# A change to a kernel

A Trainium2 kernel in raw Bass. Each change is traced through the code before it is run; then its result is given, and at the end why.

## The inputs

From the reference program:

~~~python
D_MODEL = 1024
BATCH = 1
SEQ = 512
DEPTH = 2
DEC_BATCH = 8
DEC_SEQ = 1
PAST_LEN = 4096
PAGE_SIZE = 128
N_MIXERS = 2
N_RET_LAYERS = (DEPTH + N_MIXERS - 1) // N_MIXERS
N_GDN_LAYERS = DEPTH // N_MIXERS
RET_HEADS = 4
RET_DK = D_MODEL // RET_HEADS
RET_DV = 2 * RET_DK
RET_IN = 2 * RET_HEADS * RET_DK + 2 * RET_HEADS * RET_DV
RET_CHUNK = 64
ROPE_BASE = 10000.0
GDN_HEADS = 8
GDN_DK = 128
GDN_DV = 128
GDN_QKV = GDN_HEADS * (2 * GDN_DK + GDN_DV)
GDN_IN = GDN_QKV + GDN_HEADS * GDN_DV + 2 * GDN_HEADS
CONV_W = 4
GDN_CHUNK = 64
D_FF = 2816
EPS = 1e-6
kernel_name = 'retention_gdn_macaron_decode_step'
_drawn_inputs = setup_inputs
def setup_inputs(seed: int = 0) -> dict:
    key = jax.random.key(seed)
    ks = jax.random.split(key, 17)
    f32 = jnp.float32
    def nrm(k, shape, scale):
        return jax.random.normal(k, shape, f32) * scale
    x_prompt = nrm(ks[0], (BATCH, SEQ, D_MODEL), 1.0)
    x_sample = nrm(ks[1], (DEC_BATCH, DEC_SEQ, D_MODEL), 1.0)
    state_ret = nrm(ks[2], (N_RET_LAYERS, DEC_BATCH, RET_HEADS, RET_DK, RET_DV), 1.0)
    state_gdn = nrm(ks[3], (N_GDN_LAYERS, DEC_BATCH, GDN_HEADS, GDN_DK, GDN_DV), 0.5)
    state_gdn_conv = nrm(ks[4], (N_GDN_LAYERS, DEC_BATCH, CONV_W - 1, GDN_QKV), 1.0)
    norm_g = 1.0 + nrm(ks[5], (DEPTH, 3, D_MODEL), 0.05)
    ffn_gu = nrm(ks[6], (DEPTH, 2, D_MODEL, 2 * D_FF), D_MODEL ** -0.5)
    ffn_down = nrm(ks[7], (DEPTH, 2, D_FF, D_MODEL), D_FF ** -0.5)
    ret_w_in = nrm(ks[8], (N_RET_LAYERS, D_MODEL, RET_IN), D_MODEL ** -0.5)
    ret_w_out = nrm(ks[9], (N_RET_LAYERS, RET_HEADS * RET_DV, D_MODEL), (RET_HEADS * RET_DV) ** -0.5)
    gdn_w_in = nrm(ks[10], (N_GDN_LAYERS, D_MODEL, GDN_IN), D_MODEL ** -0.5)
    gdn_conv_w = nrm(ks[11], (N_GDN_LAYERS, CONV_W, GDN_QKV), CONV_W ** -0.5)
    gdn_a_log = jnp.log(jax.random.uniform(ks[12], (N_GDN_LAYERS, GDN_HEADS), f32, 1.0, 16.0))
    dt = jnp.exp(jax.random.uniform(ks[13], (N_GDN_LAYERS, GDN_HEADS), f32, math.log(1e-3), math.log(1e-1)))
    gdn_dt_bias = dt + jnp.log(-jnp.expm1(-dt))
    gdn_norm_w = 1.0 + nrm(ks[14], (N_GDN_LAYERS, GDN_DV), 0.05)
    gdn_w_out = nrm(ks[15], (N_GDN_LAYERS, GDN_HEADS * GDN_DV, D_MODEL), (GDN_HEADS * GDN_DV) ** -0.5)
    final_g = 1.0 + nrm(ks[16], (D_MODEL,), 0.05)
    return {'x_prompt': x_prompt, 'x_sample': x_sample, 'state_ret': state_ret, 'state_gdn': state_gdn,
            'state_gdn_conv': state_gdn_conv, 'norm_g': norm_g, 'ffn_gu': ffn_gu, 'ffn_down': ffn_down,
            'ret_w_in': ret_w_in, 'ret_w_out': ret_w_out, 'gdn_w_in': gdn_w_in, 'gdn_conv_w': gdn_conv_w,
            'gdn_a_log': gdn_a_log, 'gdn_dt_bias': gdn_dt_bias, 'gdn_norm_w': gdn_norm_w,
            'gdn_w_out': gdn_w_out, 'final_g': final_g}
def setup_inputs(seed=0):
    import zlib
    import numpy as np
    out = dict(_drawn_inputs(seed))
    spreads = {}
    factors = {'gdn_norm_w': 2.707}
    for name, (base, spread) in spreads.items():
        noise = np.random.default_rng([zlib.crc32(name.encode()), seed]).standard_normal(out[name].shape)
        drawn = base * np.exp(spread * noise) if base else spread * noise
        out[name] = __import__('jax').numpy.asarray(drawn.astype(out[name].dtype))
    for name, factor in factors.items():
        out[name] = (out[name] * factor).astype(out[name].dtype)
    return out
~~~

## The kernel

This version passes the check below. Parts that the changes do not touch are left out, as marked.

~~~python
from contextlib import ExitStack
import concourse.bass as bass
from concourse import mybir
F32 = mybir.dt.float32
F32R = mybir.dt.float32r
ALU = mybir.AluOpType
ACT = mybir.ActivationFunctionType
P = 128
D, SEQ, DEC = 1024, 512, 8
KT = D // P
NTOK = SEQ + DEC
HALF = NTOK // 2
FF = 2816
FT = FF // P
EPS = 1e-6
SLOT = 16 * P
RH, RK, RV = 4, 256, 512
# ... lines 18 to 24 stand in the diff
    def __call__(self, name, turn):
        return turn * len(self.names) + self.names.index(name) + 1
    def did(self, name):
        assert self.names[self.seen % len(self.names)] == name, (name, self.names[self.seen % len(self.names)])
# ... lines 29 to 49 left out
def pairs(before, level, late, samples=None, early={}, norm={}):
    out = []
    for p in range(2):
        both = (2 * p, 2 * p + 1)
        extra = lambda at_: norm.get(at_, "").split() if p or at_[-2:] in (".0", ".1") else []
# ... lines 55 to 86 left out
GDN_T = Steps(" ".join([
# ... lines 88 to 90 left out
    pairs((["0 br kt vt kk", "0 qk mt", "1 br kt vt kk", "0 t1 a1", "1 qk mt"],
           ["0 qk mt", "1 br kt vt kk", "0 t1 a1", "1 qk mt"]), ["b t", "a"], ["u wk", "w o s"],
          early={3: (0,), 5: (2,)}, samples={1: ("r", (), ""), 2: ("", (0, 1), "wr"), 3: ("", (1,), "os"), 4: ("", (2, 3), "wr"), 5: ("", (3,), "os")},
          norm={"s.0": "kk.2 br.2", "w.1": "kt.2", "s.1": "vt.2", "a1.2": each(4, "nnA"), "last level": each(4, "nbA"), "w.2": "hu0", "s.2": "hu1", "w.3": "hu2"}),
    "hu3 hu4", each(4, "nnB"), "hu5 hu6 hu7", each(4, "nbB")]))
GDN_V = Steps(" ".join([
    "uz s0", each(10, "ux", "ca", "cb", "cc", "cd"), "ri rh rl ux10 dq0 ca10 cb10 cc10 cd10 dq1 ux11 dq2 ca11 cb11 cc11 cd11",
    "dq3 dq4 dq5 dq6 dq7",
    pairs((["0 dd n2 L l0 m0 pt qd", "1 dd n2 L l0 m0", "0 a1", "1 pt qd"],
# ... lines 100 to 102 left out
          norm={"W.1": "dd.2 n2.2", "a1.2": "ssA", "level4": "rnA", "level5": "rhA rlA", "last level": "yA0 yA1", "level6": "yzA0 yzA1 loA0 loA1",
                "S.2": "xa0", "W.3": "xa1", "S.3": "xa2"}),
    "xa3 xa4 rnB rhB rlB xa5 xa6 yB0 yzB0 yB1 yzB1 xa7 loB0 yB2 yzB2 loB1 yB3 yzB3 loB2 loB3"]))
GDN_A = Steps(" ".join([
    "ctc", each(4, "si", "sq"), "si4 cse0 sq4 si5 sq5 si6 sq6 si7 sq7 si8 cse1 si9 rt si10 si11 cse2",
    pairs((["0 eb kb d1 kd vb d2 mt", "1 eb kb", "0 t1", "1 d1 kd vb d2 mt"],
           ["0 kb d1 kd vb d2 mt", "1 eb kb", "0 t1", "1 d1 kd vb d2 mt"]), ["b t"], ["u wk", "oc"],
          norm={"oc.0": "eb.2", "d2.2": each(4, "sqA"), "level2": "rtA", "level4": "sz", "wk.2": "hiA0 hiA1"}),
# ... lines 111 to 113 left out
class Phase:
    def __init__(self, kind, slots, units, cols, norm, index):
        self.per_slot, self.per_unit = max(slots, units) // slots, max(slots, units) // units
        self.kind, self.slots, self.units, self.cols, self.norm, self.index = kind, slots, units, cols, norm, index
    def slot_done(self, k):
        return self.part0 + self.per_slot * (k - self.slot0 + 1)
    def unit_done(self, u):
        return self.part0 + self.per_unit * (u - self.unit0 + 1)
def plan():
# ... lines 123 to 135 left out
    for n, ph in enumerate(phases):
        ph.slot0, ph.unit0, ph.part0 = slot, unit, part
        slot, unit = slot + ph.slots, unit + ph.units
        part += max(ph.slots, ph.units)
        ph.next_cols = phases[n + 1].cols if n + 1 < len(phases) else 0
    return phases
def rolled(eng, n, body, peel_first=False):
    start = 0
    if peel_first:
        body(0, n == 1)
        start = 1
    if n - 1 > start:
        with eng.Fori(start, n - 1) as i:
            body(i, False)
    if n - 1 >= start:
        body(n - 1, True)
def build(nc, a, outs):
    with ExitStack() as ctx:
        def sb(name, shape, dt=F32, stack=ctx):
            return stack.enter_context(nc.sbuf_tensor(name, shape, dt))
# ... lines 156 to 161 stand in the diff
        wh = sb("wh", [P, 2, SLOT], F32R)
        wl = sb("wl", [P, 2, SLOT], F32R)
        ident = sb("ident", [P, P])
        ones = sb("ones", [P, P])
        gains = sb("gains", [P, 56])
        gain_rows = sb("gain_rows", [56, P])
        eps = sb("eps", [P, 1])
        ssq = sb("ssq", [P, NTOK])
        sq = sb("sq", [P, 2, NTOK])
        rinv = sb("rinv", [P, NTOK])
        ps = ctx.enter_context(nc.psum_tensor("ps", [P, 8, 512], F32))
# ... lines 173 to 180 left out
        acc_free = sem("acc_free")
        x_high = sem("x_high")
        x_sq = sem("x_sq")
        x_low = sem("x_low")
        x_ssq = sem("x_ssq")
        ssq_sum = sem("ssq_sum")
        ssq_root = sem("ssq_root")
        ssq_inv = sem("ssq_inv")
# ... lines 189 to 197 left out
        act_held, pool_held = sem("act_held"), sem("pool_held")
# ... lines 199 to 212 left out
        g_stored = [sem(f"g_stored{n}") for n in range(RING)]
        gs_stored = sem("gs_stored")
        eps_set = sem("eps_set")
# ... lines 216 to 221 stand in the diff
            return ap.rearrange("p (h o) -> p h o", o=1).broadcast_to([P, ap.shape[1], P])
        def every(ap):
            return ap.rearrange("p (o n) -> p o n", o=1).broadcast_to([P, GG, P])
# ... lines 225 to 234 left out
        def by_head(bank, n=P):
            return ps[:, bank, 0:GG * n].rearrange("p (h n) -> p h n", h=GG)
        with ExitStack() as st:
            xin = sb("xin", [P, 4, D], stack=st)
            xin_s = sb("xin_s", [DEC, D], stack=st)
        with ExitStack() as st:
# ... lines 241 to 268 left out
        with ExitStack() as st:
# ... lines 270 to 304 left out
            with ExitStack() as sc:
# ... lines 306 to 313 left out
            with ExitStack() as sc:
                names = "d1 d2 eb kb kd vb m mt t1 la lb u".split()
# ... lines 316 to 320 left out
        def weighed(b):
            return (sq[:, 0, 0:RV], sq[:, 1, 0:RV], ssq[:, 0:RV], spare[:] if b < RING else osum[:])[b % RING]
        def value_bank(b):
            return b if b < RING else 4 + b % 2
        wt = ssq[:, 0:GG * DEC].rearrange("p (h b) -> p h b", h=GG)
        dg = [sq[:, n, 0:GG * P].rearrange("p (h n) -> p h n", h=GG) for n in range(2)]
        ut, negup, biglo = (gcon[:, n * P:(n + 1) * P] for n in range(3))
# ... lines 328 to 337 stand in the diff
            hl = sb("hl", [P, FT, NTOK], F32R, stack=st)
        block = ctx.enter_context(nc.Block())
        @block.sync
        def _(sp):
            sp.dma_start(ident[:], a["c_ident"]).then_inc(consts, 16)
            sp.dma_start(gain_rows[0:48, :], a["norm_g"].rearrange("l n (t p) -> (l n t) p", p=P)).then_inc(consts, 16)
            sp.dma_start(gain_rows[48:56, :], a["final_g"].rearrange("(t p) -> t p", p=P)).then_inc(consts, 16)
            sp.dma_start(xin[:], a["x_prompt"].rearrange("b (c p) d -> p (b c) d", p=P)).then_inc(x_landed, 16)
            sp.dma_start(xin_s[:], a["x_sample"].rearrange("b s d -> (b s) d")).then_inc(x_landed, 16)
            def tiles(s, t0, n, cols=P):
                return raw[:, s, t0 * P:t0 * P + n * cols].rearrange("p (t c) -> p t c", c=cols)
            def ret_body(ph, h):
# ... lines 350 to 353 left out
                for j in range(RET_SLOTS):
                    s, k = j % 2, ph.slot0 + RET_SLOTS * h + j
                    sp.wait_ge(w_low, k - 1)
                    if j < 6:
                        for t in (0, 4):
                            sp.dma_start(tiles(s, 2 * t, 4, 2 * P), wi[:, t:t + 4, bass.ds(starts[j], 2 * P)]).then_inc(w_landed[s], 16)
                    else:
                        for t in (0, 2):
                            src = wo[bass.ds(h, 1), :, t:t + 2, (j - 6) * 4 * P:(j - 5) * 4 * P]
                            sp.dma_start(tiles(s, 4 * t, 2, 4 * P), src.rearrange("h p t n -> p (h t) n")).then_inc(w_landed[s], 16)
            def gdn_body(ph, g):
                wi = a["gdn_w_in"][0].rearrange("(t p) n -> p t n", p=P)
                wo = a["gdn_w_out"][0].rearrange("(g t p) n -> g p t n", p=P, t=GG)
                for j in range(GDN_SLOTS):
                    s, k = j % 2, ph.slot0 + GDN_SLOTS * g + j
                    sp.wait_ge(w_low, k - 1)
                    if j < 8:
                        c = (j // 2) * D + g * GG * P + (j % 2) * 2 * P
                        for t in (0, 4):
                            sp.dma_start(tiles(s, 2 * t, 4, 2 * P), wi[:, t:t + 4, c:c + 2 * P]).then_inc(w_landed[s], 16)
                    else:
                        for t in (0, 2):
                            sp.dma_start(tiles(s, 4 * t, 2, 4 * P), wo[g, :, t:t + 2, (j - 8) * 4 * P:(j - 7) * 4 * P])\
                                .then_inc(w_landed[s], 16)
            for ph in phases:
# ... lines 379 to 382 left out
                if ph.kind == "ret":
                    with sp.Fori(0, RH) as h:
                        ret_body(ph, h)
                    continue
                def body(i, last):
                    for s in range(2):
                        k = ph.slot0 + 2 * i + s
                        if not isinstance(k, int) or k >= 2:
                            sp.wait_ge(w_low, k - 1)
                        if ph.kind == "gate_up":
                            w = a["ffn_gu"][ph.index // 2, ph.index % 2].rearrange("(t p) n -> p t n", p=P)
                            c = (2 * i + s) * P
                            sp.dma_start(tiles(s, 0, KT), w[:, :, bass.ds(c, P)]).then_inc(w_landed[s], 16)
                            sp.dma_start(tiles(s, KT, KT), w[:, :, bass.ds(c + FF, P)]).then_inc(w_landed[s], 16)
                        if ph.kind == "down":
                            w = a["ffn_down"][ph.index // 2, ph.index % 2].rearrange("(s t p) n -> p s t n", s=2, p=P)
# ... lines 399 to 410 stand in the diff
            nc.gpsimd.memset(eps[:], EPS).then_inc(ones_set, 1)
            def sum_squares(m):
                if m:
                    pool.wait_ge(ssq_sum, m)
                for t in range(KT):
                    pool.wait_ge(x_sq, KT * m + t + 1)
                    if t == 0:
                        nc.gpsimd.tensor_copy(ssq[:], sq[:, t % 2, :]).then_inc(x_ssq, 1)
                    else:
                        pool.wait_ge(x_ssq, KT * m + t)
                        nc.gpsimd.tensor_tensor(ssq[:], ssq[:], sq[:, t % 2, :], ALU.add).then_inc(x_ssq, 1)
            ret_in = a["state_ret"][0].rearrange("b h (p t) e -> b h p t e", t=2)
            ret_new = outs[5][0].rearrange("b h (p t) e -> b h p t e", t=2)
            ret_last = outs[2][0, 0].rearrange("h (p t) e -> h p t e", t=2)
            def ret_body(ph, h):
                def state(dram, b):
                    return dram[b, bass.ds(h, 1)].rearrange("h p t e -> p (h t) e")
                first = isinstance(h, int) and h == 0
# ... lines 429 to 431 left out
                pool.sem_inc(pool_held, 1)
                pool.dma_start(head_c[:], a["c_head"][bass.ds(h, 1)].rearrange("h p n -> (h p) n")).then_inc(head_landed, 16)
                for b in range(RING):
# ... lines 435 to 437 left out
                    pool.sem_inc(pool_held, 1)
                    pool.dma_start(s_ring[:, b], state(ret_in, b)).then_inc(s_landed[b], 16)
                def store(b):
                    pool.wait_ge(ret_v, RET_V(f"w{b}", h))
                    pool.sem_inc(pool_held, 1)
                    pool.dma_start(state(ret_new, b), s_ring[:, b % RING]).then_inc(s_stored[b % RING], 16)
                for e in range(4):
# ... lines 445 to 448 left out
                    if e == 0:
                        if not first:
                            pool.wait_ge(ret_t, RET_T("n", h - 1))
                        pool.sem_inc(pool_held, 1)
# ... lines 453 to 456 left out
                for c in range(RING):
                    pool.wait_ge(s_stored[c], 32 * h + 16)
                    pool.wait_ge(ret_v, RET_V(f"d{c}", h))
                    pool.sem_inc(pool_held, 1)
                    pool.dma_start(s_ring[:, c], state(ret_in, c + RING)).then_inc(s_landed[c], 16)
                pool.wait_ge(ret_a, RET_A("s1", h))
                pool.sem_inc(pool_held, 1)
                pool.dma_start(ret_last[bass.ds(h, 1)].rearrange("h p t e -> p (h t) e"), s_out[:]).then_inc(s_out_stored, 16)
# ... lines 465 to 481 left out
            def gdn_body(ph, g):
# ... lines 483 to 486 left out
                pool.wait_ge(parts_done, ph.part0 + GDN_UNITS * g)
# ... lines 488 to 496 left out
                pool.dma_start(cols(outs[4][0, 0]), c_out[0:3]).then_inc(c_stored, 16)
                for b in range(DEC):
                    pool.dma_start(cols(outs[7][0, b]), c_out[4 + 4 * b:7 + 4 * b]).then_inc(c_stored, 16)
                add = lambda o, i0, i1, op: nc.gpsimd.tensor_tensor(o, i0, i1, op)
                for p in range(2):
# ... lines 502 to 528 left out
                    for b in range(GC * p, GC * p + GC):
                        pool.wait_ge(gdn_v, V(f"sn{b}", g))
                        pool.dma_start(state(outs[6], b), g_ring[:, b % RING]).then_inc(g_stored[b % RING], 16)
# ... lines 532 to 541 left out
                pool.dma_start(outs[3][0, 0, h0:h0 + GG].rearrange("h p e -> p h e"), gs[:]).then_inc(gs_stored, 16)
# ... lines 543 to 568 left out
        def _(pe):
            pe.wait_ge(consts, 48)
            nc.tensor.transpose(ps[:, 7, 0:56], gain_rows[:, :], ident[0:56, 0:56]).then_inc(gains_turned, 1)
            pe.wait_ge(x_landed, 32)
            for t in range(KT):
                if t >= 2:
                    pe.wait_ge(acc_free, t - 1)
# ... lines 576 to 580 left out
                nc.tensor.transpose(ps[:, b + 1, 0:DEC], xin_s[:, t * P:(t + 1) * P],
                                    ident[0:DEC, 0:DEC]).then_inc(parts_done, 1)
# ... lines 583 to 592 left out
            def norm_sum(m):
                pe.wait_ge(x_ssq, KT * (m + 1))
                if m == 0:
                    pe.wait_ge(ones_set, 2)
                    pe.wait_ge(gains_ready, 1)
                for h in range(2):
                    m_ = nc.tensor.matmul(ps[:, 6 + h, 0:HALF], ones[:], ssq[:, h * HALF:(h + 1) * HALF],
                                          start=True, stop=True)
                m_.then_inc(ssq_sum, 1)
# ... lines 602 to 785 left out
            def gdn_body(ph, g):
# ... lines 787 to 900 left out
                for p in range(2):
# ... lines 902 to 949 left out
                    if p == 0:
                        pe.wait_ge(acc_free, ph.unit0 + GDN_UNITS * g + 15)
# ... lines 952 to 956 left out
                    if p:
                        pe.wait_ge(acc_free, ph.unit0 + GDN_UNITS * g + 16)
# ... lines 959 to 1038 left out
                            m_.then_inc(parts_done, 1)
                for n in range(2, KT):
                    pe.wait_ge(acc_free, ph.unit0 + GDN_UNITS * g + 16 + n - 1)
# ... lines 1042 to 1047 stand in the diff
                    gdn_pre(ph)
                    for g in range(2):
                        gdn_body(ph, g)
# ... lines 1051 to 1054 left out
                if ph.kind == "gate_up":
                    def body(i, last):
                        for s in range(2):
                            k = ph.slot0 + 2 * i + s
                            pe.wait_ge(w_low, k + 1)
                            if isinstance(i, int) and i == 0 and s == 0:
                                for t in range(KT):
                                    if t == (3 if ph.index else KT - 1):
                                        norm_sum(ph.norm)
                                    pe.wait_ge(x_low, KT * ph.norm + t + 1)
                                    for g in range(2):
                                        if t == 0 and ph.index:
                                            pe.wait_ge(acc_free, ph.unit0 + g - 1)
                                        m_ = products(g, s, 1, g * KT * P + t * P, P, xh, xl, t, t == 0, t == KT - 1)
# ... lines 1069 to 1071 left out
                            for g in range(2):
                                u = ph.unit0 + 2 * (2 * i + s) + g
                                pe.wait_ge(acc_free, u - 1)
                                m_ = products(g, s, KT, g * KT * P, P, xh, xl, 0, True, True)
                                m_.then_inc(parts_done, 1)
                    rolled(pe, ph.slots // 2, body, True)
                if ph.kind == "down":
                    pe.wait_ge(h_low, FT * (ph.index + 1))
                    def body(i, last):
                        for q in range(2):
                            u = ph.unit0 + 2 * i + q
# ... lines 1083 to 1101 stand in the diff
                act.wait_ge(w_landed[s], 16 * (k - s) + 32)
                if not isinstance(k, int) or k >= 2:
                    act.wait_ge(parts_done, ph.slot_done(k - 2) if done is None else done)
                nc.scalar.activation(wh[:, s, 0:cols], raw[:, s, 0:cols], ACT.Copy).then_inc(w_high, 1)
            def scaled(m, t, q, initial=True):
                if initial:
                    act.wait_ge(acc_free, t + 1)
                nc.scalar.activation(xh[:, t, :], x[:, t, :], ACT.Copy, scale=gains[:, KT * m + t:KT * m + t + 1]).then_inc(x_high, 1)
                if m or t >= 2:
                    act.wait_ge(x_ssq, KT * m + t - 1)
                nc.scalar.activation(sq[:, q, :], x[:, t, :], ACT.Square).then_inc(x_sq, 1)
            def root_of(m):
                act.wait_ge(ssq_sum, m + 1)
                nc.scalar.activation(halves(rinv[:]), ps[:, 6:8, 0:HALF], ACT.Sqrt, scale=1.0 / D,
                                     bias=eps[:, 0:1]).then_inc(ssq_root, 1)
# ... lines 1117 to 1121 left out
            def ret_body(ph, h, last):
                def split_next(j):
                    if not (last and j == RET_SLOTS - 1 and not ph.next_cols):
                        cols = ph.next_cols if last and j == RET_SLOTS - 1 else ph.cols
                        split(ph, ph.slot0 + RET_SLOTS * h + j + 1, (j + 1) % 2, cols,
                              ph.part0 + RET_UNITS * h + RET_SLOT_DONE[j])
                first = isinstance(h, int) and h == 0
                for j in range(4):
                    split_next(j)
                    if first and j == 0:
                        root_of(ph.norm - 1)
                def decay(b):
                    act.wait_ge(s_landed[b % RING], 32 * h + 16 * (b // RING) + 16)
                    nc.scalar.activation(s_ring[:, b % RING], s_ring[:, b % RING], ACT.Copy, scale=head_c[:, SEQ + 4:SEQ + 5])\
# ... lines 1136 to 1139 left out
                for c in range(4):
                    act.wait_ge(ret_t, RET_T(f"v{c}", h))
                    nc.scalar.activation(vtok[:, c, :], ps[:, 4 + c, :], ACT.Copy).then_inc(ret_a, RET_A.did(f"v{c}"))
# ... lines 1143 to 1145 left out
                nc.scalar.activation(vst[0:DEC, :], ps[0:DEC, 7, :], ACT.Copy).then_inc(ret_a, RET_A.did("vs"))
                for e in range(4):
                    act.wait_ge(ret_t, RET_T(f"o{e}", h))
                    nc.scalar.activation(ro[:, e, :], ps[:, 4 + e, :], ACT.Copy).then_inc(ret_a, RET_A.did(f"o{e}"))
# ... lines 1150 to 1155 left out
                for t in range(2):
                    act.wait_ge(ret_t, RET_T(f"s{t}", h))
                    nc.scalar.activation(s_out[:, t, :], ps[:, 4 + t, :], ACT.Copy).then_inc(ret_a, RET_A.did(f"s{t}"))
# ... lines 1159 to 1161 left out
                for g in range(4):
# ... lines 1163 to 1168 left out
                    act.wait_ge(acc_free, ph.unit0 + RET_UNITS * h + 8 + g + 1)
# ... lines 1170 to 1173 left out
                    nc.scalar.activation(yh[:, g, 0:SEQ], ro[:, g, :], ACT.Copy).then_inc(ret_a, RET_A.did(f"hi{g}"))
                    if g % 2 == 1:
                        split_next(5 + g // 2)
                for n in range(KT):
                    if n == 3:
                        split_next(7)
                    if last:
                        act.wait_ge(acc_free, ph.unit0 + RET_UNITS * h + 12 + n + 1)
# ... lines 1182 to 1194 left out
            def gdn_body(ph, g, last):
# ... lines 1196 to 1204 left out
                nc.scalar.activation(c_old[:], ps[:, 6, 0:12 * 3 * DEC], ACT.Copy).then_inc(gdn_a, A.did("ctc"))
                for n in range(12):
# ... lines 1207 to 1214 left out
                    if n in (4, 8, 11):
# ... lines 1216 to 1219 left out
                        nc.scalar.activation(c_out[:, y_, :], ps[0:TAIL, 7, :], ACT.Copy).then_inc(gdn_a, A.did(f"cse{y_}"))
                    if n < 8:
                        if n == 0:
                            act.wait_ge(x_ssq, KT * ph.norm)
# ... lines 1224 to 1238 left out
                for p in range(2):
                    both = [(2 * p + x_, 4 - 4 * x_, chain[x_]) for x_ in range(2)]
                    def copy(dst, bank, name, f_=ACT.Copy):
                        nc.scalar.activation(dst, by_head(bank), f_).then_inc(gdn_a, A.did(name))
# ... lines 1243 to 1252 left out
                    def decays_and_rows(c, bb, ch):
                        act.wait_ge(gdn_p, Q(f"n1.{c}", g))
                        nc.scalar.activation(ch["d1"][:], ch["d1"][:], ACT.Exp, scale=-1.0).then_inc(gdn_a, A.did(f"d1.{c}"))
# ... lines 1256 to 1263 left out
                    def middle(l, c, bb, ch):
                        t_(f"t{l}.{c}")
                        nc.scalar.activation(blocks(flat(ch["t1"]), l, 1), blocks(ps[:, bb + 3, :], l, 1), ACT.Copy).then_inc(gdn_a, A.did(f"t{l}.{c}"))
# ... lines 1267 to 1281 left out
                    for l in range(1, LV + 1):
# ... lines 1283 to 1294 left out
                        if p and l == 4:
                            act.wait_ge(acc_free, ph.unit0 + GDN_UNITS * g + 16)
                            nc.scalar.activation(gz[:], gz[:], ACT.Silu).then_inc(gdn_a, A.did("sz"))
                    for c, bb, ch in both:
# ... lines 1299 to 1302 left out
                        if c == 2:
                            for n in range(2):
                                v(f"yzA{n}")
                                both_ = slice(2 * n, 2 * n + 2)
                                nc.scalar.activation(gyh[:, both_, part["A"]], gq[:, both_, part["A"]], ACT.Copy).then_inc(gdn_a, A.did(f"hiA{n}"))
                    for c, bb, ch in both:
                        t_(f"o.{c}")
                        nc.scalar.activation(gq[:, :, c * P:(c + 1) * P], by_head(bb + 1), ACT.Copy).then_inc(gdn_a, A.did(f"oc.{c}"))
# ... lines 1311 to 1319 left out
                for h in range(GG):
                    v(f"yzB{h}")
                    nc.scalar.activation(gyh[:, h, part["B"]], gq[:, h, part["B"]], ACT.Copy).then_inc(gdn_a, A.did(f"hiB{h}"))
                for n in range(KT):
                    if n == 3:
                        split_next(9)
# ... lines 1326 to 1331 stand in the diff
                    for g in range(2):
                        gdn_body(ph, g, g == 1)
                if ph.kind == "ret":
# ... lines 1335 to 1338 left out
                if ph.kind == "gate_up":
                    def body(i, last):
                        for s in range(2):
# ... lines 1342 to 1344 left out
                            if isinstance(i, int) and i == 0 and s == 0:
                                root_of(ph.norm)
                            j = 2 * i + s
                            n = FT * ph.index + j
                            act.wait_ge(acc_free, ph.unit0 + 2 * j + 1)
                            nc.scalar.activation(gate[:], gate[:], ACT.Silu).then_inc(gate_ready, 1)
                            act.wait_ge(h_ready, n + 1)
                            act.sem_inc(act_held, 1)
                            nc.scalar.activation(hh[:, j, :], up[:], ACT.Copy).then_inc(h_high, 1)
                    rolled(act, ph.slots // 2, body, True)
                if ph.kind == "down":
                    def body(i, last):
                        for q in range(2):
                            for s in range(2):
                                k = ph.slot0 + 4 * i + 2 * q + s
                                cols = ph.next_cols if last and q == 1 and s == 1 else ph.cols
# ... lines 1361 to 1379 stand in the diff
                dve.wait_ge(w_high, k + 1)
                nc.vector.tensor_tensor(wl[:, s, 0:cols], raw[:, s, 0:cols], wh[:, s, 0:cols].bitcast(F32),
                                        ALU.subtract).then_inc(w_low, 1)
            def scaled_low(m, t):
                dve.wait_ge(x_high, KT * m + t + 1)
                nc.vector.scalar_tensor_tensor(xl[:, t, :], x[:, t, :], gains[:, bass.ds(KT * m + t, 1)],
                                               xh[:, t, :].bitcast(F32), ALU.mult, ALU.subtract).then_inc(x_low, 1)
            dve.wait_ge(gains_turned, 1)
            nc.vector.tensor_copy(gains[:], ps[:, 7, 0:56]).then_inc(gains_ready, 1)
            dve.wait_ge(gains_ready, 1)
            for t in range(KT):
# ... lines 1391 to 1394 left out
                m_.then_inc(acc_free, 1)
                if t == 1:
                    split(phases[0], 0, 0, SLOT)
                if t:
                    scaled_low(0, t - 1)
            scaled_low(0, KT - 1)
            def ret_body(ph, h, last):
# ... lines 1402 to 1405 left out
                def arrived(j):
                    dve.wait_ge(parts_done, ph.part0 + RET_UNITS * h + j + 1)
                def freed(j):
                    dve.wait_ge(acc_free, ph.unit0 + RET_UNITS * h + j + 1)
                first = isinstance(h, int) and h == 0
                V, A, T = RET_V, RET_A, RET_T
                for j, (dst, scale, name) in enumerate(((rq, 1.0, "q"), (rk, RET_SCALE, "k"))):
                    split_next(j)
                    if first and j == 0:
                        dve.wait_ge(ssq_root, ph.norm)
                        nc.vector.reciprocal(rinv[:], rinv[:]).then_inc(ssq_inv, 1)
                        dve.wait_ge(ssq_inv, ph.norm)
                        dve.wait_ge(ret_consts, 48)
                        nc.vector.tensor_tensor(cosr[:], cosr[:], rinv[:], ALU.mult).then_inc(ret_tables, 1)
                        nc.vector.tensor_tensor(sinr[:], sinr[:], rinv[:], ALU.mult).then_inc(ret_tables, 1)
# ... lines 1421 to 1427 left out
                    mul(rot[:, 0, :], 0, sinr).then_inc(acc_free, 1)
                    arrived(2 * j + 1)
                    mul(rot[:, 1, :], 1, sinr)
                    mul(dst[:, 1, :], 1, cosr).then_inc(acc_free, 1)
# ... lines 1432 to 1434 left out
                for e in range(4):
# ... lines 1436 to 1438 left out
                    nc.vector.tensor_tensor(halves(rv[:, e, :]), pair(e), halves(rinv[:]), ALU.mult).then_inc(acc_free, 1)
# ... lines 1440 to 1484 left out
                nc.vector.reciprocal(rinv_o[:], rinv_o[:]).then_inc(ret_v, V.did("ro"))
# ... lines 1486 to 1493 left out
                for g in range(4):
                    dve.wait_ge(ret_v, V("ro", h))
                    nc.vector.tensor_tensor(ro[:, g, :], ro[:, g, :], rinv_o[:], ALU.mult).then_inc(ret_v, V.did(f"on{g}"))
                    if g == 3:
# ... lines 1498 to 1502 left out
                        nc.vector.reciprocal(rinv_s[:], rinv_s[:]).then_inc(ret_v, V.did("rs"))
# ... lines 1504 to 1510 left out
                    nc.vector.tensor_tensor(halves(rg[:, g, :]), pair(g), halves(rinv[:]), ALU.mult).then_inc(acc_free, 1)
# ... lines 1512 to 1525 left out
                for n in range(KT):
                    arrived(12 + n)
                    xt = halves(x[:, n, :])
                    nc.vector.tensor_tensor(xt, pair(n), xt, ALU.add).then_inc(acc_free, 1)
# ... lines 1530 to 1537 left out
            def gdn_pre(ph):
# ... lines 1539 to 1544 left out
                dve.wait_ge(ssq_root, ph.norm)
                nc.vector.reciprocal(rinv[:], rinv[:]).then_inc(ssq_inv, 1)
                dve.wait_ge(ssq_inv, ph.norm)
# ... lines 1548 to 1581 left out
                    did(nc.vector.tensor_scalar(y_, y_, 0.0, None, ALU.max), "sp")
# ... lines 1583 to 1605 left out
            def gdn_body(ph, g, last):
# ... lines 1607 to 1672 left out
                def gate_unit(n):
                    dve.wait_ge(parts_done, ph.part0 + GDN_UNITS * g + 12 + n + 1)
                    nc.vector.tensor_tensor(halves(gz[:, n, :]), pair(n), halves(rinv[:]), ALU.mult).then_inc(acc_free, 1)
# ... lines 1676 to 1831 left out
                for n in range(KT):
                    dve.wait_ge(parts_done, ph.part0 + GDN_UNITS * g + 16 + n + 1)
                    xt = x[:, n, part["B"]]
                    nc.vector.tensor_tensor(xt, ps[:, 7 - 4 * (n % 2), 0:NTOK - 2 * P], xt, ALU.add).then_inc(acc_free, 1)
                    if n == 3:
                        split_next(9)
                    if last:
                        scaled_low(ph.norm, n)
            def mixer_stored(index):
                if index == 1:
                    for n in range(RING):
                        dve.wait_ge(s_stored[n], 32 * RH)
                    dve.wait_ge(s_out_stored, 16 * RH)
                if index == 3:
# ... lines 1846 to 1851 stand in the diff
                    for g in range(2):
                        gdn_body(ph, g, g == 1)
                if ph.kind == "ret":
# ... lines 1855 to 1858 left out
                if ph.kind == "gate_up":
                    def body(i, last):
                        for s in range(2):
# ... lines 1862 to 1864 left out
                            if isinstance(i, int) and i == 0 and s == 0:
                                dve.wait_ge(ssq_root, ph.norm + 1)
                                nc.vector.reciprocal(rinv[:], rinv[:]).then_inc(ssq_inv, 1)
                                dve.wait_ge(ssq_inv, ph.norm + 1)
# ... lines 1869 to 1871 left out
                            if not isinstance(n, int) or n > 0:
                                dve.wait_ge(h_low, n)
                            for g, t_ in ((0, gate), (1, up)):
                                dve.wait_ge(parts_done, ph.unit_done(ph.unit0 + 2 * j + g))
                                nc.vector.tensor_tensor(halves(t_[:]), pair(g), halves(rinv[:]), ALU.mult).then_inc(acc_free, 1)
                            dve.wait_ge(gate_ready, n + 1)
                            dve.wait_ge(acc_free, ph.unit0 + 2 * j + 2)
                            nc.vector.tensor_tensor(up[:], up[:], gate[:], ALU.mult).then_inc(h_ready, 1)
                            dve.wait_ge(h_high, n + 1)
                            nc.vector.tensor_tensor(hl[:, j, :], up[:], hh[:, j, :].bitcast(F32), ALU.subtract).then_inc(h_low, 1)
                    rolled(dve, ph.slots // 2, body, True)
                if ph.kind == "down":
                    def body(i, last):
                        for q in range(2):
# ... lines 1886 to 1889 left out
                                    split(ph, k + 1, (s + 1) % 2, cols)
                            t = 2 * i + q
                            dve.wait_ge(parts_done, ph.unit_done(ph.unit0 + t))
# ... lines 1893 to 1906 stand in the diff
         ((1, 1, 8, 128, 128), 'float32'), ((1, 1, 3, 3072), 'float32'), ((1, 8, 4, 256, 512), 'float32'),
         ((1, 8, 8, 128, 128), 'float32'), ((1, 8, 3, 3072), 'float32')]
def tables():
# ... lines 1910 to 1943 left out
def kernel(**inputs):
# ... lines 1945 to 1955 left out
    outs = []
    for i, (shape, dtype) in enumerate(_OUTS):
        outs.append(nc.dram_tensor(f"out_{i}_dram", shape, _mybir.dt.from_np(_np.dtype(dtype)), kind="ExternalOutput").ap())
# ... lines 1959 to 1961 left out
~~~

## The check

Each version is built for the chip and then run in the instruction-level simulator with its race detector on. The run must end, and the outputs must be finite and agree with the reference within bounds. A version can fail by a data race, a semaphore race, a deadlock, NaN or inf, wrong values, a read of memory that it has not written, or a refusal by the build. The simulator fills memory that was never written with NaN and refuses most reads of bytes that still belong to an earlier tile. The race detector takes semaphore waits and drains, with what follows from them, as order. Queue order serves between TensorE's matmuls and transposes, except in the row-tile case below; on another engine it does not order a compute instruction's write after an earlier compute instruction's read, whatever the distance. It also counts as data races, when nothing orders them, two engines on one PSUM bank and 32-partition quadrant, reads included; two matmuls from different row tiles of one tiling mode into one bank and quadrant; and two Pool instructions in which different Q7 cores both read or both write the same 16 partitions, the cores being counted from each operand's start partition. A wait on an engine's compute instruction covers its earlier compute instructions. Most reads of SBUF or PSUM bytes last written under another tensor's name are refused, padding included.

## Change 1, to the kernel above

~~~diff
--- before.py
+++ after.py
@@ -18,7 +18,6 @@
 RET_SCALE = RK ** -0.5
 RING = 4
 LOW = 32
-Y_PARTS = ((0, 4), (4, 6), (6, 8))
 class Steps:
     def __init__(self, names):
         self.names, self.seen = names.split(), 0
@@ -156,6 +155,9 @@
         def sem(name):
             return ctx.enter_context(nc.semaphore(name))
         x = sb("x", [P, KT, NTOK])
+        with ExitStack() as st:
+            y_tok = sb("y_tok", [P, 4, D], stack=st)
+            y_new = sb("y_new", [DEC, D], stack=st)
         xh = sb("xh", [P, KT, NTOK], F32R)
         xl = sb("xl", [P, KT, NTOK], F32R)
         raw = sb("raw", [P, 2, SLOT])
@@ -216,6 +218,7 @@
         rst_zero = sem("rst_zero")
         softplus_ready = sem("softplus_ready")
         y_ready, y_turned, y_out = sem("y_ready"), sem("y_turned"), sem("y_out")
+        y_roots, y_inv, y_by_v, y_by_a = sem("y_roots"), sem("y_inv"), sem("y_by_v"), sem("y_by_a")
         y_stored = sem("y_stored")
         phases = plan()
         def heads(ap):
@@ -328,10 +331,6 @@
         levels = [gcon[:, (3 + n) * P:(4 + n) * P] for n in range(7)]
         smask = gcon[:, 10 * P:10 * P + DEC]
         with ExitStack() as st:
-            yy = sb("yy", [P, KT, NTOK], stack=st)
-            y_tok = sb("y_tok", [P, 4, D], stack=st)
-            y_new = sb("y_new", [DEC, D], stack=st)
-        with ExitStack() as st:
             gate = sb("gate", [P, NTOK], stack=st)
             up = sb("up", [P, NTOK], stack=st)
             hh = sb("hh", [P, FT, NTOK], F32R, stack=st)
@@ -399,12 +398,12 @@
                             sp.dma_start(tiles(s, 0, 6), w[:, s, 0:6, bass.ds(i * P, P)]).then_inc(w_landed[s], 16)
                             sp.dma_start(tiles(s, 6, 5), w[:, s, 6:11, bass.ds(i * P, P)]).then_inc(w_landed[s], 16)
                 rolled(sp, ph.slots // 2, body, ph.slot0 == 0)
-            for t0, t1 in Y_PARTS:
-                sp.wait_ge(y_out, 2 * t1)
-                for c in range(4):
-                    sp.dma_start(outs[0][0, c * P:(c + 1) * P, t0 * P:t1 * P], y_tok[:, c, t0 * P:t1 * P]).then_inc(y_stored, 16)
+            for c, (done, n) in enumerate(((y_by_v, 1), (y_by_a, 1), (y_by_v, 2), (y_by_v, 3))):
+                sp.wait_ge(done, n)
+                sp.dma_start(outs[0][0, c * P:(c + 1) * P, :], y_tok[:, c, :]).then_inc(y_stored, 16)
+            sp.wait_ge(y_by_a, 2)
             sp.dma_start(outs[1].rearrange("b s d -> (b s) d"), y_new[:]).then_inc(y_stored, 16)
-            sp.wait_ge(y_stored, 16 * (4 * len(Y_PARTS) + 1))
+            sp.wait_ge(y_stored, 16 * 5)
         @block.gpsimd
         def _(pool):
             nc.gpsimd.memset(ones[:], 1.0).then_inc(ones_set, 1)
@@ -1042,6 +1041,14 @@
                     for t in range(GG):
                         m_ = out_part(n, "B", t)
                     m_.then_inc(parts_done, 1)
+            def turn_y(t, q):
+                pe.wait_ge(y_ready, t + 1)
+                if not isinstance(t, int) or t >= 2:
+                    pe.wait_ge(y_out, 2 * t - 2)
+                part_ = (gate, up)[q]
+                for c in range(4):
+                    nc.tensor.transpose(ps[:, 4 + q, c * P:(c + 1) * P], part_[:, c * P:(c + 1) * P], ident[:])
+                nc.tensor.transpose(ps[0:DEC, 6 + q, 0:P], part_[:, SEQ:NTOK], ident[:]).then_inc(y_turned, 1)
             for ph in phases:
                 if ph.kind == "gdn":
                     first_units(ph, False)
@@ -1083,19 +1090,18 @@
                             pe.wait_ge(acc_free, u - 1)
                             for s in range(2):
                                 k = ph.slot0 + 4 * i + 2 * q + s
+                                if s and ph.norm == 6 and not (isinstance(i, int) and i == 0 and q == 0):
+                                    turn_y(2 * i + q - 1, 1 - q)
                                 pe.wait_ge(w_low, k + 1)
                                 m_ = products(q, s, 11, 0, P, hh, hl, 11 * s, s == 0, s == 1)
                                 m_.then_inc(parts_done, 1)
-                    rolled(pe, ph.units // 2, body)
-            norm_sum(6)
-            for t in range(KT):
-                pe.wait_ge(y_ready, t + 1)
-                if t >= 2:
-                    pe.wait_ge(y_out, 2 * t - 2)
-                b = 2 * (t % 2)
-                for c in range(4):
-                    nc.tensor.transpose(ps[:, b, c * P:(c + 1) * P], yy[:, t, c * P:(c + 1) * P], ident[:])
-                nc.tensor.transpose(ps[0:DEC, b + 1, 0:P], yy[:, t, SEQ:NTOK], ident[:]).then_inc(y_turned, 1)
+                    rolled(pe, ph.units // 2, body, ph.norm == 6)
+            turn_y(KT - 1, 1)
+            pe.wait_ge(x_ssq, KT * 7)
+            pe.wait_ge(y_out, 2 * KT - 2)
+            for c in range(4):
+                nc.tensor.matmul(ps[:, 4, c:c + 1], ssq[:, c * P:(c + 1) * P], ones[:, 0:1], start=True, stop=True)
+            nc.tensor.matmul(ps[0:DEC, 4, 4:5], ssq[:, SEQ:NTOK], ones[:, 0:1], start=True, stop=True).then_inc(ssq_sum, 1)
         @block.scalar
         def _(act):
             def split(ph, k, s, cols, done=None):
@@ -1326,6 +1332,12 @@
                     if last:
                         act.wait_ge(acc_free, ph.unit0 + GDN_UNITS * g + 16 + n + 1)
                         scaled(ph.norm, n, n % 2, False)
+            def y_copied(t, q):
+                act.wait_ge(y_turned, t + 1)
+                act.sem_inc(act_held, 1)
+                nc.scalar.activation(y_tok[:, :, bass.ds(t * P, P)], by_head(4 + q), ACT.Copy).then_inc(y_out, 1)
+                act.sem_inc(act_held, 1)
+                nc.scalar.activation(y_new[:, bass.ds(t * P, P)], ps[0:DEC, 6 + q, 0:P], ACT.Copy).then_inc(y_out, 1)
             for ph in phases:
                 if ph.kind == "gdn":
                     root_of(ph.norm - 1)
@@ -1361,19 +1373,24 @@
                                 if cols:
                                     split(ph, k + 1, (s + 1) % 2, cols)
                             t = 2 * i + q
+                            if ph.norm == 6 and not (isinstance(t, int) and t == 0):
+                                y_copied(t - 1, 1 - q)
                             act.wait_ge(acc_free, ph.unit0 + t + 1)
-                            act.sem_inc(act_held, 1)
-                            nc.scalar.activation(xh[:, t, :], x[:, t, :], ACT.Copy,
-                                                 scale=gains[:, bass.ds(KT * ph.norm + t, 1)]).then_inc(x_high, 1)
+                            if ph.norm < 6:
+                                act.sem_inc(act_held, 1)
+                                nc.scalar.activation(xh[:, t, :], x[:, t, :], ACT.Copy,
+                                                     scale=gains[:, bass.ds(KT * ph.norm + t, 1)]).then_inc(x_high, 1)
                             act.wait_ge(x_ssq, KT * ph.norm + t - 1)
                             act.sem_inc(act_held, 1)
                             nc.scalar.activation(sq[:, q, :], x[:, t, :], ACT.Square).then_inc(x_sq, 1)
-                    rolled(act, ph.units // 2, body)
-            root_of(6)
-            for t in range(KT):
-                act.wait_ge(y_turned, t + 1)
-                nc.scalar.activation(y_tok[:, :, t * P:(t + 1) * P], by_head(2 * (t % 2)), ACT.Copy).then_inc(y_out, 1)
-                nc.scalar.activation(y_new[:, t * P:(t + 1) * P], ps[0:DEC, 2 * (t % 2) + 1, 0:P], ACT.Copy).then_inc(y_out, 1)
+                    rolled(act, ph.units // 2, body, ph.norm == 6)
+            y_copied(KT - 1, 1)
+            act.wait_ge(ssq_sum, 7)
+            nc.scalar.activation(rinv[:, 0:4], ps[:, 4, 0:4], ACT.Sqrt, scale=1.0 / D, bias=eps[:, 0:1]).then_inc(y_roots, 1)
+            nc.scalar.activation(rinv[0:DEC, 4:5], ps[0:DEC, 4, 4:5], ACT.Sqrt, scale=1.0 / D, bias=eps[0:DEC, 0:1]).then_inc(y_roots, 1)
+            act.wait_ge(y_inv, 2)
+            nc.scalar.activation(y_tok[:, 1, :], y_tok[:, 1, :], ACT.Copy, scale=rinv[:, 1:2]).then_inc(y_by_a, 1)
+            nc.scalar.activation(y_new[:], y_new[:], ACT.Copy, scale=rinv[0:DEC, 4:5]).then_inc(y_by_a, 1)
         @block.vector
         def _(dve):
             def split(ph, k, s, cols):
@@ -1846,6 +1863,10 @@
                     for n in range(RING):
                         dve.wait_ge(g_stored[n], 64)
                     dve.wait_ge(gs_stored, 32)
+            def y_scaled(t, q):
+                if not isinstance(t, int) or t >= 2:
+                    dve.wait_ge(y_turned, t - 1)
+                nc.vector.tensor_scalar((gate, up)[q][:], x[:, t, :], gains[:, bass.ds(6 * KT + t, 1)], None, ALU.mult).then_inc(y_ready, 1)
             for ph in phases:
                 if ph.kind == "gdn":
                     gdn_pre(ph)
@@ -1893,14 +1914,19 @@
                             xt = halves(x[:, t, :])
                             m_ = nc.vector.scalar_tensor_tensor(xt, pair(q), 0.5, xt, ALU.mult, ALU.add)
                             m_.then_inc(acc_free, 1)
-                            scaled_low(ph.norm, t)
-                    rolled(dve, ph.units // 2, body)
-            dve.wait_ge(ssq_root, 7)
-            nc.vector.reciprocal(rinv[:], rinv[:]).then_inc(ssq_inv, 1)
-            dve.wait_ge(ssq_inv, 7)
-            for t in range(KT):
-                nc.vector.scalar_tensor_tensor(yy[:, t, :], x[:, t, :], gains[:, 6 * KT + t:6 * KT + t + 1], rinv[:], ALU.mult, ALU.mult)\
-                    .then_inc(y_ready, 1)
+                            if ph.norm < 6:
+                                scaled_low(ph.norm, t)
+                            else:
+                                dve.wait_ge(acc_free, ph.unit0 + t + 1)
+                                y_scaled(t, q)
+                    rolled(dve, ph.units // 2, body, ph.norm == 6)
+            dve.wait_ge(y_roots, 2)
+            nc.vector.reciprocal(rinv[:, 0:4], rinv[:, 0:4]).then_inc(y_inv, 1)
+            nc.vector.reciprocal(rinv[0:DEC, 4:5], rinv[0:DEC, 4:5]).then_inc(y_inv, 1)
+            dve.wait_ge(y_inv, 2)
+            dve.wait_ge(y_out, 2 * KT)
+            for c in (0, 2, 3):
+                nc.vector.tensor_scalar(y_tok[:, c, :], y_tok[:, c, :], rinv[:, c:c + 1], None, ALU.mult).then_inc(y_by_v, 1)
 _INS = ['x_prompt', 'x_sample', 'state_ret', 'state_gdn', 'state_gdn_conv', 'gdn_w_in', 'gdn_conv_w', 'gdn_a_log',
         'gdn_dt_bias', 'gdn_norm_w', 'gdn_w_out', 'norm_g', 'ffn_gu', 'ffn_down', 'ret_w_in', 'ret_w_out', 'final_g']
 _OUTS = [((1, 512, 1024), 'float32'), ((8, 1, 1024), 'float32'), ((1, 1, 4, 256, 512), 'float32'),
~~~

### Trace

1. The diff, in order.
- `Y_PARTS` goes.
- `y_tok` [P,4,D] and `y_new` [DEC,D] are allocated after `x` in a stack that closes before `xh` and `xl`.
- Semaphores `y_roots`, `y_inv`, `y_by_v`, `y_by_a` are added.
- `yy` and the old `y_tok`, `y_new` go.
- SP stores four token chunks and `y_new`, then waits for 80 on `y_stored`.
- PE gains `turn_y` (banks 4+q, 6+q, reading `gate`/`up`), called inside the last down phase. Five N=1 matmuls into bank 4 replace `norm_sum(6)`.
- ACT gains `y_copied`, skips the `xh` write at norm 6, and takes roots into `rinv` columns 0 to 4.
- DVE gains `y_scaled`, skips `scaled_low` at norm 6, and ends with reciprocals and scaling.
- The last down loop peels its first trip on PE, ACT and DVE.

2. Addresses. `x` is followed by `y_tok`, 16384 bytes, and `y_new`, 4096 bytes. `xh` is 8*520*4 = 16640 bytes and starts where `y_tok` did, so `y_tok` lies inside `xh`, and `y_new` covers the tail of `xh` and the start of `xl`. Does anything still use those during the last down phase? Its products read `hh` and `hl`; `if ph.norm < 6` removes both the `xh` write and `scaled_low`. The last readers are the final gate_up's PE products. The first `y_copied` waits for `y_turned` 1, which PE raises after them. DVE's earlier `xl` writes and `xh` reads reached PE through `x_low`. The overlap is ordered.

3. Does a read see old `xh` bytes under the name `y_tok`? Each `y_copied` writes all four chunks at columns 128t to 128t+127; t = 0 to 7 covers 1024 columns. `y_new` is likewise covered on 8 partitions. The first reads come after all eight, so every byte has its new name.

4. Loop values. Units number 8, so `rolled(..., 4, body, True)` runs i = 0 as an int, i = 1, 2 in registers, and i = 3 as an int. PE calls `turn_y(2*i+q-1, 1-q)` at s = 1: i=0,q=1 gives t=0, buffer 0; i=1,q=0 gives t=1, buffer 1; i=3,q=1 gives t=6, buffer 0. The tail does t=7, buffer 1. ACT's sequence is the same. Buffer parity matches `y_scaled(t, q)`, with even t in `gate`.

5. Buffer reuse. `y_scaled(t)` waits `y_turned >= t-1`, meaning tiles 0 to t-2 are turned: at t=2 the value is 1, at t=7 it is 6. For `turn_y`, `y_out >= 2*t-2` means tiles through t-2 are copied, two increments each: t=1 in a register asks 0, t=2 asks 2, t=7 asks 12. Thus banks 4+q and 6+q are read out before being rewritten, while ACT may read only the other pair.

6. First writes of `gate` and `up`. DVE at t=0 overwrites `gate`, which its own multiply read in gate_up; DVE afterwards waited `h_high`, and ACT raised that after waiting `h_ready`, so the read is covered. At t=1 it overwrites `up`, read by the DVE subtraction that raises `h_low`; PE waited `h_low` at `FT * (ph.index + 1)` and DVE then waited `parts_done`. ACT's read of `up` is covered by `h_high`. Queue order is not needed for either.

7. Does DVE read `x[:, t, :]` too early? The add raises `acc_free`, and `dve.wait_ge(acc_free, ph.unit0 + t + 1)` precedes `y_scaled`. Gain column 6*8+t is 48 to 55, the `final_g` rows.

8. Could PE and the splits lock? At unit t, s=1, PE waits for `y_ready` t, from DVE body t-1. That body first needs slots 2t-1 and 2t split. ACT's split of slot 2t waits for `parts_done` of slot 2t-2, done in unit t-1. Body t-1 also needs the products of unit t-1, done, and `y_turned` t-2, done. ACT body t splits slots 2t+1 and 2t+2; the latter needs slot 2t, which PE issues before `turn_y(t-1)`. `y_copied(t-1)` then needs only that turn. `turn_y(t-1)` asks for 2t-4 on `y_out`, supplied through body t-2. At t=1 and t=7 the same chain moves; there is no cycle. `next_cols` is 0, so no extra split is asked at the end.

9. PSUM neighbours. The body of `pair` is left out. Its two-deep waits and the former use of banks 6 and 7 by `norm_sum` beside gate_up products do not settle the mapping alone. The old tail turned into banks 0 to 3 after the units were drained. The DVE add names `pair(q)` with q in 0, 1; if each pair is two consecutive banks, as `ps[:, 6:8, 0:HALF]` suggests for `halves`, they are 0 to 3, disjoint from 4 to 7. The norm 5 root's read of banks 6 and 7 finished before DVE's `ssq_root` wait and subsequent `acc_free`, which PE awaited.

10. Final sums. PE waits `x_ssq` 56, then `y_out` 14, so tile 6 has left bank 4; tile 7 sits in banks 5 and 7. Each matmul has a stationary of 128 (or 8) token columns and `ones[:, 0:1]` moving, giving out[token] = sum over p. The Trainium skill's PSUM page says a starting matmul clears bits over the bank but not data, so columns 0 to 3 survive later starts, and none of them accumulates. `ssq_sum` goes from 6 to 7, which ACT awaits. Pool needed only 6 for its last round.

11. Removed waits. Skipping `x_high` and `x_low` at norm 6 leaves no consumer waiting. ACT still waits `acc_free` before Square and `x_ssq >= 48+t-1` before reusing `sq`; at t=0 that is 47, past the previous reader of `sq[:, 0]`.

12. `rinv`. ACT overwrites columns 0 to 4 after many `acc_free` waits, which follow DVE's last gate_up reads. DVE awaits `y_roots` 2, inverts on the same partitions, then awaits `y_inv` 2 before using the values as scalars. ACT also awaits `y_inv` 2. The VectorE page warns that the drain does not protect a same-engine scalar read; the wait supplies that protection.

13. In-place scaling. DVE waits `y_out` 16. ACT reading its own `y_tok` and `y_new` copies: `y_inv` follows DVE's wait on `y_roots`, raised by ACT after those copies, so they are covered. DVE takes chunks 0, 2, 3 and ACT takes chunk 1, disjoint columns. Token c*128+p sits at partition p, matching `rinv[:, c:c+1]`.

14. Stores. SP takes chunk 0 at `y_by_v` 1, chunk 1 at `y_by_a` 1, chunks 2 and 3 at `y_by_v` 2 and 3, and `y_new` at `y_by_a` 2. Five DMAs give 80. Each done semaphore has one producing engine, so no wait can be met by another's increments.

15. Operands. Fp32 transposes, ACT PSUM reads into SBUF, [P,1] fp32 scalars and bias on 8 partitions are legal; no Pool instruction touches PSUM. Memory does not grow, since `y_tok` and `y_new` sit under `xh` and `xl`.

16. Weighing. No fault was found. The riskiest access is the `y_tok` write over `xh`, closed by `act.wait_ge(y_turned, t + 1)` behind PE's last `xh` reads. The remaining doubt is the unprinted `pair` mapping and the builder's handling of the register expressions. The forecast is a pass.

Verdict before the run: it passes the check (chance of passing: 87 in 100).

### Result

The version passed the check.

## Why change 1 passed

A near version deadlocked:

~~~text
DeadlockException: Deadlock detected!
simulate(): machine quiescent with 45 timeline(s) still parked — deadlock:
  core 0 I-11651: parked on SemWait { wait: SyncWait { sync_type: semaphore, id: 163, ant_name: Some("y_ready"), wait_mode: sem_ge_imm, wait_value: Some(1), wait_reg: None }, receive_overhead_ns: 29 }
  core 0 I-11669:
~~~

From that version to this one:

~~~diff
--- before.py
+++ after.py
@@ -1918,5 +1918,5 @@
                                 scaled_low(ph.norm, t)
                             else:
-                                dve.wait_ge(acc_free, ph.unit_done(ph.unit0 + t) - ph.part0 + ph.unit0)
+                                dve.wait_ge(acc_free, ph.unit0 + t + 1)
                                 y_scaled(t, q)
                     rolled(dve, ph.units // 2, body, ph.norm == 6)
~~~

The fragile point is the wait between the residual add and `y_scaled`. On VectorE the add raises `acc_free` once per unit, and `y_scaled` reads the `x[:, t, :]` that the add wrote. The printed wait asks for `ph.unit0 + t + 1`, exactly the add's own increment, already issued ahead of it on the same queue. At t=0 that is `unit0 + 1`, and at t=7 `unit0 + 8`. The VectorE skill page says the drain does not make a same-engine read after write safe, so some wait is needed.

The near version computed `ph.unit_done(ph.unit0 + t) - ph.part0 + ph.unit0`. `unit_done` counts `parts_done`, and in this phase each unit has two slots (`k = ph.slot0 + 4 * i + 2 * q + s`), so `per_unit` is 2 and the value is `unit0 + 2 * (t + 1)`. At t=0 VectorE waits for `unit0 + 2`, an increment that only its own next trip issues. `y_ready` therefore stays at 0, and the message shows I-11651 parked on `y_ready` at 1, likely `turn_y` for tile 0. The rule comes from the code: a queue must not wait for its own later increment. Past that wait the tile exchange is acyclic, since `turn_y` asks for `y_out` 2t-2 and `y_scaled` for `y_turned` t-1.

On a chip. No chip run of this version is shown, and a pass in the simulator leaves that open.

The trace in hindsight. The forecast was right. Step 7 named the deciding wait, with the correct value `ph.unit0 + t + 1`, though it did not compare it with the two slots per unit; steps 5 and 8 closed the exchange of tiles, with y_out 2t-2 and 2t-4 recounting correctly. Step 9 rested on the left-out body of `pair`, guessing banks 0 to 3; the passing run reported no bank conflict there, which settles that doubt for the simulator only. The doubt in step 16 about register expressions is settled for the build too.

To carry over. When a wait on an engine's own increments is added inside a loop, count that semaphore's increments issued before the wait on the first trip. Do not reuse a count taken from another semaphore that rises at a different rate per unit.
